# A change to a kernel

A Trainium2 kernel in raw Bass. Each change is traced through the code before it is run; then its result is given, and at the end why.

## The inputs

From the reference program:

~~~python
D_MODEL = 1024
BATCH = 1
SEQ = 512
DEPTH = 1
GRID_W = 64
CTX_LEN = 256
N_MOD = 6
EPS = 1e-6
SGU_WIDTH = 1024
SGU_GROUPS = 8
SGU_GROUP_DIM = SGU_WIDTH // SGU_GROUPS
CHUNK = 128
MLA_HEADS = 8
QK_NOPE = 128
QK_ROPE = 64
V_DIM = 128
Q_RANK = 256
KV_RANK = 128
ROPE_THETA = 10000.0
Q_BLOCK = 128
PEER_HEADS = 8
N_KEYS = 128
N_EXPERTS = N_KEYS * N_KEYS
PEER_QK = 256
PEER_HALF = PEER_QK // 2
TOPK_HALF = 16
PEER_TOPK = 16
PEER_BLOCK = 128
OFF_U = 0
OFF_V = OFF_U + SGU_WIDTH
OFF_Q = OFF_V + SGU_WIDTH
OFF_KV = OFF_Q + Q_RANK
OFF_KR = OFF_KV + KV_RANK
OFF_GA = OFF_KR + QK_ROPE
OFF_GB = OFF_GA + D_MODEL
IN_WIDTH = OFF_GB + D_MODEL
kernel_name = 'hybrid_sgu_mla_peer_dit_layer'
_drawn_inputs = setup_inputs
def setup_inputs(seed: int = 0) -> dict:
    key = jax.random.key(seed)
    ks = jax.random.split(key, 26)
    L, D = DEPTH, D_MODEL
    def nrm(k, shape, scale):
        return jax.random.normal(k, shape, jnp.float32) * scale
    def gain(k, shape):
        return 1.0 + 0.05 * jax.random.normal(k, shape, jnp.float32)
    return {
        'x': nrm(ks[0], (BATCH, SEQ, D), 1.0),
        'c': nrm(ks[1], (BATCH, D), 1.0),
        'ctx': nrm(ks[2], (BATCH, CTX_LEN, D), 1.0),
        'c_ctx': nrm(ks[3], (D,), 1.0),
        'w_mod': nrm(ks[4], (L, D, N_MOD * D), 0.5 * D ** -0.5),
        'b_mod': nrm(ks[5], (L, N_MOD * D), 0.02),
        'g_pre1': gain(ks[6], (L, D)),
        'g_post1': gain(ks[7], (L, D)),
        'g_pre2': gain(ks[8], (L, D)),
        'g_post2': gain(ks[9], (L, D)),
        'w_in': nrm(ks[10], (L, D, IN_WIDTH), D ** -0.5),
        'g_q': gain(ks[11], (L, Q_RANK)),
        'g_kv': gain(ks[12], (L, KV_RANK)),
        'w_uq': nrm(ks[13], (L, Q_RANK, MLA_HEADS * (QK_NOPE + QK_ROPE)), Q_RANK ** -0.5),
        'w_ukv': nrm(ks[14], (L, KV_RANK, MLA_HEADS * (QK_NOPE + V_DIM)), KV_RANK ** -0.5),
        'g_sgu': gain(ks[15], (L, SGU_WIDTH)),
        'w_s': nrm(ks[16], (L, SGU_GROUPS, CHUNK, CHUNK), CHUNK ** -0.5),
        'b_s': nrm(ks[17], (L, SGU_GROUPS, CHUNK), 0.02),
        'w_pa': nrm(ks[18], (L, SGU_WIDTH, D), SGU_WIDTH ** -0.5),
        'w_pb': nrm(ks[19], (L, MLA_HEADS * V_DIM, D), (MLA_HEADS * V_DIM) ** -0.5),
        'w_o': nrm(ks[20], (L, D, D), D ** -0.5),
        'w_pq': nrm(ks[21], (L, D, PEER_HEADS * PEER_QK), D ** -0.5),
        'k1': nrm(ks[22], (L, N_KEYS, PEER_HALF), PEER_HALF ** -0.5),
        'k2': nrm(ks[23], (L, N_KEYS, PEER_HALF), PEER_HALF ** -0.5),
        'u_exp': nrm(ks[24], (L, N_EXPERTS, D), D ** -0.5),
        'v_exp': nrm(ks[25], (L, N_EXPERTS, D), D ** -0.5),
    }
def setup_inputs(seed=0):
    import zlib
    import numpy as np
    out = dict(_drawn_inputs(seed))
    spreads = {}
    factors = {'g_post2': 3.786, 'g_q': 3.999}
    for name, (base, spread) in spreads.items():
        noise = np.random.default_rng([zlib.crc32(name.encode()), seed]).standard_normal(out[name].shape)
        drawn = base * np.exp(spread * noise) if base else spread * noise
        out[name] = jnp.asarray(drawn.astype(out[name].dtype))
    for name, factor in factors.items():
        out[name] = (out[name] * factor).astype(out[name].dtype)
    return out
~~~

## The kernel

This version passes the check below. Parts that the changes do not touch are left out, as marked.

~~~python
from contextlib import ExitStack, contextmanager
import numpy as np
import concourse.bass as bass
from concourse import mybir
F32 = mybir.dt.float32
F32R = mybir.dt.float32r
BF16 = mybir.dt.bfloat16
U32 = mybir.dt.uint32
I32 = mybir.dt.int32
ACT = mybir.ActivationFunctionType
ALU = mybir.AluOpType
AX = mybir.AxisListType
P = 128
D = 1024
KD = D // P
SEQ = 512
CTX = 256
NT = SEQ // P
# ... lines 19 to 33 left out
PH = 8
NK = 128
# ... lines 36 to 40 left out
STAGE = 32
# ... lines 42 to 46 left out
PARTS = ((0, 0), (0, 1), (1, 0))
class Link:
    def __init__(self, eng, sem):
        self.eng, self.sem, self.n, self.base = eng, sem, 0, 0
    def __call__(self, ins, turn=None):
        ins.then_inc(self.sem, 1)
        self.n += 1
        self.eng.wait_ge(self.sem, self.base + self.n)
        if turn is not None:
            self.eng.sem_inc(turn, 1)
    @contextmanager
    def loop(self, trips, per):
        start = self.base + self.n
        with self.eng.Fori(0, trips) as i:
            self.base, self.n = i * per + start, 0
            yield i
            assert self.n == per, (self.n, per)
        self.base, self.n = start + trips * per, 0
def col(i, n=1):
    return bass.ds(i, n)
def layer(nc, x, c, ctx_in, c_ctx, w_mod, b_mod, g_pre1, g_post1, g_pre2, g_post2, w_in, g_q, g_kv, w_uq, w_ukv,
# ... lines 68 to 78 left out
    with ExitStack() as top:
        sems = {}
        def sem(name):
            if name not in sems:
                sems[name] = top.enter_context(nc.semaphore(name))
            return sems[name]
        placed = {}
        SLOT = KD * CH * 4
        def sb(name, shape, dtype=F32, scope=top):
            placed[name] = -(-nc.sbuf_base // 32) * 32
            return scope.enter_context(nc.sbuf_tensor(name, shape, dtype))
        def over(name, base, shape, at=0, dtype=F32R):
            return nc.alloc_sbuf_tensor_at(name, shape, dtype, offset=placed[base] + at)
        x_sb = sb("x_sb", [P, NT, D])
# ... lines 93 to 98 left out
        rstd2 = sb("rstd2", [P, NT])
        mod2 = sb("mod2", [P, 2, KD])
        PS = top.enter_context(nc.psum_tensor("PS", [P, 8, CH], F32))
# ... lines 102 to 119 left out
        hT = sb("hT", [P, KD, SEQ], scope=late)
# ... lines 121 to 124 left out
        with ExitStack() as here:
            def tmp(name, shape, dtype=F32):
                return sb(name, shape, dtype, scope=here)
# ... lines 128 to 131 left out
            h_hl = [over("h_hi", "ctx_sb", [P, KD, SEQ]), over("h_lo", "hT", [P, KD, SEQ])]
# ... lines 133 to 161 left out
            J_U = J_V + 2 * NT + 2 + 4
            J_SGU = J_U + KD
            vec_in, x_in, ctx_in_s, tab_in = sem("vec_in"), sem("x_in"), sem("ctx_in"), sem("tab_in")
            full, read = sem("bank_full"), sem("bank_read")
            h_high, h_low, v_high, v_low, v_used, u_high, u_low = (sem(n) for n in ("h_high", "h_low", "v_high", "v_low", "v_used", "u_high", "u_low"))
            block = here.enter_context(nc.Block())
            @block.sync
            def _(sp):
                sp.wait_ge(vec_in, 7 * 16)
                load(sp, 0)
                sp.dma_start(x_sb[:, :, :], x[0].rearrange("(t p) d -> p t d", p=P)).then_inc(x_in, 16)
# ... lines 173 to 185 left out
                sp.wait_ge(full, J_KR)
# ... lines 187 to 196 left out
                sp.wait_ge(full, J_SGU)
# ... lines 198 to 200 left out
            def _(pool):
                nc.gpsimd.memset(ident[:, :], 0.0).then_inc(sem("ident_zero"), 1)
                nc.gpsimd.memset(eps[:, :], EPS).then_inc(sem("eps_set"), 1)
                pool.wait_ge(sem("ident_zero"), 1)
                nc.gpsimd.affine_select(out=ident[:, :], in_=ident[:, :], compare_op=ALU.not_equal, fill=1.0, base=0,
                                        pattern=[[-1, P]], channel_multiplier=1).then_inc(sem("ident_set"), 1)
                kr = chunk(pool, 4)[:, :, Q_RANK + KV_RANK:LATENT]
                for twin in range(2):
                    o = twin * ROPE
                    nc.gpsimd.tensor_copy(krw[:, :, 0, o:o + ROPE], kr).then_inc(sem("krw_set"), 1)
                    for half in range(2):
# ... lines 212 to 217 stand in the diff
                                (C_GQ, g_q[0]), (C_GKV, g_kv[0])):
                    v = src.rearrange("(r p) -> r p", p=P)
                    act.dma_start(rows[r0:r0 + v.shape[0], :], v).then_inc(vec_in, 16)
                link = Link(act, sem("act_link1"))
                job = 0
                def take(fn):
                    nonlocal job
                    act.wait_ge(full, job + 1)
# ... lines 226 to 238 left out
                nc.scalar.activation(root[:, :], ssq[:, :], ACT.Sqrt, bias=eps[:, :], scale=1.0 / D).then_inc(sem("root_x"), 1)
# ... lines 240 to 245 left out
                for k in range(0, KD, 2):
                    act.wait_ge(full, job + 1)
# ... lines 248 to 250 left out
                def v_hi(p):
# ... lines 252 to 256 left out
                    else:
                        act.wait_ge(full, J_V + NT)
                    nc.scalar.copy(v_piece[:, p % 2, 0, :, :], w[:, :, p % 2 * 2 * P:(p % 2 + 1) * 2 * P]).then_inc(v_high, 1)
                def u_hi(m):
# ... lines 261 to 263 left out
                    elif m < 4:
                        act.wait_ge(full, J_V + 2 * NT)
                    else:
                        act.wait_ge(full, J_U + m - 3)
# ... lines 268 to 313 left out
            def _(dve):
                link = Link(dve, sem("dve_link1"))
                dve.wait_ge(sem("root_x"), 1)
                link(nc.vector.reciprocal(rstd[:, :], root[:, :]))
                for t in range(NT):
                    nc.vector.tensor_scalar(xn[:, t, :], x_sb[:, t, :], rstd[:, t:t + 1], None, ALU.mult).then_inc(sem("xn_done"), 1)
                for t in range(NC):
                    nc.vector.tensor_scalar(cn[:, t, :], ctx_sb[:, t, :], rstd[:, NT + t:NT + t + 1], None, ALU.mult).then_inc(sem("xn_done"), 1)
# ... lines 322 to 324 left out
                nc.vector.tensor_tensor(mod1[:, :, :], mod_raw[:, :, :], bias, ALU.add).then_inc(sem("mod1_done"), 1)
                dve.wait_ge(sem("mod1_done"), 1)
                nc.vector.scalar_tensor_tensor(out=a1[:, :, :], in0=mod1[:, KD:2 * KD, :], scalar=1.0, in1=gain,
                                               op0=ALU.add, op1=ALU.mult).then_inc(sem("mod1_done"), 1)
                def v_lo(p):
                    dve.wait_ge(v_high, p + 1)
                    w = w_ring[:, slot_of[5 + p // 2], :, p % 2 * 2 * P:(p % 2 + 1) * 2 * P]
                    nc.vector.tensor_tensor(v_piece[:, p % 2, 1, :, :], w, v_piece[:, p % 2, 0, :, :].bitcast(F32), ALU.subtract).then_inc(v_low, 1)
                def u_lo(m):
                    dve.wait_ge(u_high, m + 1)
                    w = w_ring[:, slot_of[7 + m // 4], :, m % 4 * P:(m % 4 + 1) * P]
                    nc.vector.tensor_tensor(u_piece[:, m % 4, 1, :, :], w, u_piece[:, m % 4, 0, :, :].bitcast(F32), ALU.subtract).then_inc(u_low, 1)
# ... lines 337 to 341 left out
                for t in range(NT + NC):
                    if t < NT:
                        nc.vector.tensor_scalar(zq[:, t, 0:Q_RANK], zq[:, t, 0:Q_RANK], lrstd[:, 0, t:t + 1], None, ALU.mult).then_inc(sem("zn_done"), 1)
                    nc.vector.tensor_scalar(zq[:, t, Q_RANK:], zq[:, t, Q_RANK:], lrstd[:, 1, t:t + 1], None, ALU.mult).then_inc(sem("zn_done"), 1)
                for k in range(KD):
                    dve.wait_ge(h_high, k + 1)
                    nc.vector.tensor_tensor(h_hl[1][:, k, :], hT[:, k, :], h_hl[0][:, k, :].bitcast(F32), ALU.subtract).then_inc(h_low, 1)
                dve.wait_ge(tab_in, 80)
                dve.wait_ge(read, J_KR + 2)
                link(nc.vector.tensor_tensor(kr_raw[:, 0, :], kr_raw[:, 0, :], cos_sb[:, :], ALU.mult))
                link(nc.vector.tensor_tensor(kr_raw[:, 1, :], kr_raw[:, 1, :], sin_sb[:, :], ALU.mult))
                link(nc.vector.tensor_tensor(krT[:, 0:SEQ], kr_raw[:, 0, :], kr_raw[:, 1, :], ALU.add))
# ... lines 354 to 358 left out
                link(nc.vector.reciprocal(vrstd[:, :], vroot[:, :]))
                for t in range(NT):
                    nc.vector.scalar_tensor_tensor(out=xn[:, t, :], in0=xn[:, t, :], scalar=vrstd[:, t:t + 1], in1=gs_rep,
# ... lines 362 to 371 stand in the diff
                    sv = PS[:, (J_SGU + g) % 8].rearrange("p (n q) -> p n q", n=NT)
                    sv_b = junk[:, (g % 2) * CH:(g % 2 + 1) * CH].rearrange("p (n q) -> p n q", n=NT)
                    link(nc.vector.tensor_tensor(sv_b, sv, bs_rep[:, g, :].unsqueeze(1).to_broadcast([P, NT, P]), ALU.add))
                    nc.vector.tensor_tensor(o_aT[:, g, :], o_aT[:, g, :], junk[:, (g % 2) * CH:(g % 2 + 1) * CH], ALU.mult).then_inc(sem("sgu_done"), 1)
            @block.tensor
            def _(pe):
# ... lines 378 to 384 left out
                nc.tensor.transpose(bank()[:, 0:C_END], rows[:, :], ident[0:C_END, 0:C_END]).then_inc(full, 1)
                job += 1
                pe.wait_ge(sem("silu_done"), 1)
                for n in range(4):
# ... lines 389 to 393 left out
                    last.then_inc(full, 1)
# ... lines 395 to 398 left out
                last.then_inc(full, 1)
                job += 1
                pe.wait_ge(sem("xn_done"), NT)
                for k in range(KD):
# ... lines 403 to 407 left out
                    last.then_inc(full, 1)
                    job += 1
                pe.wait_ge(sem("xn_done"), NT + NC)
                for k in range(0, KD, 2):
# ... lines 412 to 415 left out
                    last.then_inc(full, 1)
# ... lines 417 to 499 left out
        with ExitStack() as here:
            def tmp(name, shape, dtype=F32):
                return sb(name, shape, dtype, scope=here)
# ... lines 503 to 530 left out
            block = here.enter_context(nc.Block())
# ... lines 532 to 542 left out
            def _(sp):
                sp.dma_start(cos_sb[:, :], rope_cos).then_inc(rep_in, 16)
                sp.dma_start(sin_sb[:, :], rope_sin).then_inc(rep_in, 16)
                for g, (seg, gain) in enumerate(((2, g_post1), (5, g_post2))):
                    sp.dma_start(gates[:, g, :], gain[0].partition_broadcast(P)).then_inc(rep_in, 16)
                    sp.dma_start(bmod_rep[:, g, :], b_mod[0][seg * D:(seg + 1) * D].partition_broadcast(P)).then_inc(rep_in, 16)
                def load_pair(h):
                    width = 2 * (NOPE + ROPE)
                    sp.dma_start(wq[:, :, :], w_uq[0].rearrange("(k p) n -> p k n", p=P)[:, :, bass.ds(h * width, width)]).then_inc(pair_in, 16)
                    width = 2 * (NOPE + VD)
                    sp.dma_start(wkv[:, :, :].rearrange("p h n -> p (h n)"), w_ukv[0][:, bass.ds(h * width, width)]).then_inc(pair_in, 16)
                load_pair(0)
                for n in range(FRONT + RING, MODS):
                    sp.wait_ge(w_used, 4 + n - FRONT - RING + 1)
                    load(sp, n)
                sp.wait_ge(mod_full, 5)
                load_merge(sp, 0)
                load_merge(sp, 1)
                with sp.Fori(1, HPAIRS) as h:
                    sp.wait_ge(proj_full, h * PROJ)
                    load_pair(h)
            @block.tensor
            def _(pe):
# ... lines 566 to 655 left out
            def _(act):
# ... lines 657 to 691 left out
            def _(dve):
# ... lines 693 to 701 left out
                for s in range(4):
# ... lines 703 to 705 left out
                    nc.vector.tensor_tensor(gates[:, g, part], bmod_rep[:, g, part], gates[:, g, part], ALU.mult).then_inc(mod_read, 1)
                dve.wait_ge(kr_high, 1)
                nc.vector.tensor_tensor(kr[1][:, :], krT[:, :], kr[0][:, :].bitcast(F32), ALU.subtract).then_inc(kr_low, 1)
                with link.loop(HPAIRS, 4 + 2 * PER) as h:
                    for job, (bank, part) in enumerate(proj_jobs()):
                        if job == 2:
# ... lines 712 to 716 left out
                            nc.vector.tensor_tensor(qr[:, 1, :], rot[:, 0, :], qr[:, 0, :].bitcast(F32), ALU.subtract).then_inc(rope_done, 1)
                        dve.wait_ge(proj_read, h * PROJ + (job + 1))
                        nc.vector.tensor_tensor(part(1), bank, part(0).bitcast(F32), ALU.subtract).then_inc(proj_low, 1)
                    def largest(n):
# ... lines 721 to 724 left out
                        nc.vector.tensor_scalar(neg_s[:, b, :], top_s[:, b, :], -SCALE, None, ALU.mult).then_inc(max_done, 1)
                    def low(n):
                        dve.wait_ge(pt_copied, h * PER + (n + 2))
                        at = slice(n % NT * P, (n % NT + 1) * P)
                        nc.vector.tensor_tensor(pT[:, 1, :, at], pt_bank(n), pT[:, 0, :, at].bitcast(F32), ALU.subtract).then_inc(pt_low, 1)
# ... lines 730 to 732 left out
                    def normalise(n):
# ... lines 734 to 736 left out
                        nc.vector.tensor_scalar(probs[:, b, :], probs[:, b, :], rden[:, b, :], None, ALU.mult).then_inc(probs_done, 1)
# ... lines 738 to 751 left out
        with ExitStack() as here:
            def tmp(name, shape, dtype=F32):
                return sb(name, shape, dtype, scope=here)
            src_hi = [tmp(f"{n}_hi", [P, KD, SEQ], F32R) for n in ("hT", "o_aT", "oT")]
            src = [[hi, over(f"{n}_lo", n, [P, KD, SEQ])] for hi, n in zip(src_hi, ("hT", "o_aT", "oT"))]
# ... lines 757 to 762 stand in the diff
            ysq = tmp("ysq", [P, 2, NT])
            yroot = tmp("yroot", [P, 2, NT])
            yrstd = tmp("yrstd", [P, 1, NT])
# ... lines 766 to 772 stand in the diff
                for n in range(2, 8):
                    sp.wait_ge(piece_low, 4 * (n - 1))
                    load_merge(sp, n)
                for h in range(2):
                    sp.wait_ge(piece_low, 4 * (7 + h))
                    sp.dma_start(w_ring[:, h], w_o_k[:, :, h * CH:(h + 1) * CH]).then_inc(wo_in[h], 16)
                sp.wait_ge(m_low, KD)
                sp.dma_start(x_sb[:, :, :], x[0].rearrange("(t p) d -> p t d", p=P)).then_inc(x_again, 16)
                for s in range(4):
                    if s % 2 == 0:
                        sp.wait_ge(y_full if s else y_half, NT)
                    sp.dma_start(w_ring[:, PQ_SLOT[s]], w_pq_k[:, :, s * CH:(s + 1) * CH]).then_inc(pq_in[s], 16)
            @block.tensor
            def _(pe):
# ... lines 787 to 813 left out
            def _(act):
# ... lines 815 to 844 left out
                for t in range(NT):
                    for kind in range(2):
# ... lines 847 to 851 left out
                        nc.scalar.activation(yroot[:, kind, t:t + 1], ysq[:, kind, t:t + 1], ACT.Sqrt, bias=eps[:, :], scale=1.0 / D).then_inc(root3, 1)
            @block.vector
            def _(dve):
                link = Link(dve, sem("dve_link3"))
                def low(g):
                    n, j = g // 4, g % 4
                    dve.wait_ge(piece_high, g + 1)
                    nc.vector.tensor_tensor(piece[:, j, 1, :, :], m_raw[:, n % 2, j, :, :], piece[:, j, 0, :, :].bitcast(F32), ALU.subtract).then_inc(piece_low, 1)
                def m_lo(n):
                    dve.wait_ge(m_high, n + 1)
                    nc.vector.tensor_tensor(m[1][:, n, :], mT[:, n, :], m[0][:, n, :].bitcast(F32), ALU.subtract).then_inc(m_low, 1)
                def wo_lo(h):
                    dve.wait_ge(wo_high, h + 1)
                    nc.vector.tensor_tensor(wo[1][:, h, :, :], w_ring[:, h], wo[0][:, h, :, :].bitcast(F32), ALU.subtract).then_inc(wo_low, 1)
                for j in range(4):
                    low(j)
                    if j != 1:
                        i = max(j - 1, 0)
                        for k in range(KD):
                            dve.wait_ge(src_high, i * KD + k + 1)
                            nc.vector.tensor_tensor(src[i][1][:, k, :], (hT, o_aT, oT)[i][:, k, :], src_hi[i][:, k, :].bitcast(F32), ALU.subtract).then_inc(src_low, 1)
                for n in range(8):
# ... lines 874 to 877 left out
                    for j in range(4):
                        if n < 7:
                            low(4 * (n + 1) + j)
                        if j >= 2:
# ... lines 882 to 885 left out
                            nc.vector.tensor_tensor(prod[:, j - 2, :], sig[:, n % 2, j - 2, :], PS[:, n % 2 * 4 + j, :], ALU.mult).then_inc(prod_done, 1)
                    dve.wait_ge(prod_done, 2 * n + 2)
                    nc.vector.tensor_tensor(mT[:, n, :], prod[:, 0, :], prod[:, 1, :], ALU.add).then_inc(m_done, 1)
# ... lines 889 to 891 left out
                dve.wait_ge(x_again, 16)
                for t in range(NT):
                    y = PS[:, 2 * t:2 * t + 2, :].rearrange("p b n -> p (b n)")
                    scaled = prod[:, :, :].rearrange("p b n -> p (b n)")
                    dve.wait_ge(root3, 2 * t + 1)
                    link(nc.vector.reciprocal(yrstd[:, 0, t:t + 1], yroot[:, 0, t:t + 1]))
                    if t:
                        dve.wait_ge(x1_done, t)
                    nc.vector.scalar_tensor_tensor(out=scaled, in0=y, scalar=yrstd[:, 0, t:t + 1], in1=gates[:, 0, :], op0=ALU.mult, op1=ALU.mult).then_inc(y_read, 1)
                    dve.wait_ge(y_read, t + 1)
# ... lines 902 to 907 stand in the diff
        hidden = top.enter_context(ExitStack())
        h2 = [sb(f"h2_{n}", [P, KD, SEQ], F32R, scope=hidden) for n in ("hi", "lo")]
        s_all = w_ring[:, 0:2].rearrange("p r k n -> p (r k n)").rearrange("p (t h k) -> p t h k", t=NT, h=2 * PH)
        u_raw = w_ring[:, 2:4].rearrange("p r k n -> p (r k n)").rearrange("p (r a d) -> p r a d", r=PAIRS, a=2)
        u_in = [sem(f"u_in{r}") for r in range(PAIRS)]
# ... lines 913 to 919 stand in the diff
            sp.dma_start(u_raw[:, q, :, :], u_v[:, bass.ds(pair * 2, 2), :]).then_inc(u_in[q], 16)
# ... lines 921 to 934 stand in the diff
            @block.sync
            def _(sp):
                sp.dma_start(k_sb[:, 0, :], k1[0]).then_inc(k_in, 16)
                sp.dma_start(k_sb[:, 1, :], k2[0]).then_inc(k_in, 16)
# ... lines 939 to 944 stand in the diff
                for k in range(KD):
# ... lines 946 to 952 stand in the diff
                        pe.wait_ge(q_read, n - 7)
                    if n == 8:
                        pe.wait_ge(k_in, 32)
                        for i in range(2):
                            last = nc.tensor.transpose(PS[:, 0, i * P:(i + 1) * P], k_sb[:, i, :], ident[:, :])
# ... lines 958 to 970 stand in the diff
                    if t >= 2:
                        pe.wait_ge(key_read, t - 1)
                    for n in range(2 * PH):
                        last = nc.tensor.matmul(PS[:, t % 2 * 4 + n // 4, n % 4 * NK:(n % 4 + 1) * NK], qT[:, n, t * P:(t + 1) * P], kT[:, n % 2, :], start=True, stop=True)
                    last.then_inc(key_full, 1)
            @block.scalar
            def _(act):
                def w_high(n):
                    c_, m = n // 4, n % 4
                    act.wait_ge(pq_in[c_], 16)
                    nc.scalar.copy(w_hl[0][:, m, :, :], w_ring[:, PQ_SLOT[c_], :, m * P:(m + 1) * P]).then_inc(whi_done, 1)
                w_high(0)
                for k in range(KD):
                    act.wait_ge(h2_full, k + 1)
                    nc.scalar.activation(h2[0][:, k, :], PS[:, k, :], ACT.Identity, bias=mod2[:, 0, k:k + 1], scale=mod2[:, 1, k:k + 1]).then_inc(h2_hi, 1)
                for n in range(1, 4):
                    w_high(n)
                for n in range(2 * PH):
                    if n == 8:
                        act.wait_ge(kt_full, 1)
                        nc.scalar.copy(kT[:, :, :], PS[:, 0, 0:2 * P].rearrange("p (i n) -> p i n", i=2)).then_inc(kt_read, 1)
                    act.wait_ge(q_full, n + 1)
                    nc.scalar.copy(qT[:, n, :], PS[:, n % 8, :]).then_inc(q_read, 1)
                    if n + 4 < 2 * PH:
                        w_high(n + 4)
                act.wait_ge(wlo_done, 16)
                for t in range(NT):
                    act.wait_ge(key_full, t + 1)
# ... lines 999 to 1016 stand in the diff
            def tmp(name, shape, dtype=F32):
                return sb(name, shape, dtype, scope=here)
            uT = [tmp(f"uT_{n}", [P, 2, KD, P], F32R) for n in ("hi", "lo")]
            a_out = tmp("a_out", [P, 2, 2, SEQ])
            s_cur = tmp("s_cur", [P, 2 * PH, NK])
            s_rest = tmp("s_rest", [P, 2 * PH, NK])
            best = tmp("best", [P, 2 * PH, TOP])
            best_i = tmp("best_i", [P, 2 * PH, TOP], U32)
            best_f = tmp("best_f", [P, 2 * PH, TOP])
            cand = s_cur[:, :, :].rearrange("p h k -> p (h k)").rearrange("p (h c) -> p h c", h=PH)
            cand_rest = s_rest[:, :, :].rearrange("p h k -> p (h k)").rearrange("p (h c) -> p h c", h=PH)
            picks = s_rest[:, :, :].rearrange("p h k -> p (h k)").rearrange("p (s a) -> p s a", a=TOP)
            top_v = tmp("top_v", [P, PH, TOP])
# ... lines 1030 to 1033 left out
            expo = tmp("expo", [P, PH, TOP])
            total = tmp("total", [P, PH])
            iota_i = tmp("iota_i", [P, NK], I32)
            iota_f = tmp("iota_f", [P, TOP])
# ... lines 1038 to 1043 stand in the diff
            ut_full, ut_hi, ut_lo = sem("ut_full"), sem("ut_hi"), sem("ut_lo")
            a_full, a_done, a_stored = sem("a_full"), sem("a_done"), [sem(f"a_stored{r}") for r in range(2)]
            s_cur_set, s_used, soft_in, soft_out, chosen_done = sem("s_cur_set"), sem("s_used"), sem("soft_in"), sem("soft_out"), sem("chosen_done")
            slot_full, slot_read, hot_done = sem("slot_full"), sem("slot_read"), sem("hot_done")
            w_full, w_read, w_stored = sem("wgt_full"), sem("wgt_read"), [sem(f"wgt_stored{r}") for r in range(2)]
            iota_set, turn = sem("iota_set"), sem("turn")
            LOW = -3.0e38
            block = here.enter_context(nc.Block())
            @block.sync
            def _(sp):
                with sp.Fori(0, NK // 2 // PAIRS - 1) as i:
# ... lines 1055 to 1060 stand in the diff
            @block.gpsimd
            def _(pool):
                nc.gpsimd.iota(iota_i[:, :], pattern=[[1, NK]], base=0, channel_multiplier=0).then_inc(iota_set, 1)
            CREDIT = HOTS
            @block.tensor
            def _(pe):
# ... lines 1067 to 1121 left out
            def _(act):
                act.sem_inc(a_done, CREDIT)
                act.sem_inc(w_read, CREDIT)
                for r in range(2):
                    act.sem_inc(a_stored[r], 16)
                    act.sem_inc(w_stored[r], 16)
# ... lines 1128 to 1133 left out
                def gelu(i, j):
                    s = j // 2 % 2
                    if j % 2 == 0:
                        act.wait_ge(a_stored[s], i * 64 + 16 * (j // 4) + 16)
                    act.wait_ge(a_full, i * 16 + (j + 1 + CREDIT))
                    nc.scalar.activation(a_out[:, s, j % 2, :], PS[:, 2 + j % 2, :], ACT.Gelu_apprx_tanh).then_inc(a_done, 1)
                    if j % 2:
                        act.wait_ge(a_done, i * 16 + (j + 1 + CREDIT))
                        act.dma_start(act_dram[:, bass.ds(i * 16 + (j - 1), 2), :], a_out[:, s, :, :]).then_inc(a_stored[s], 16)
# ... lines 1143 to 1159 left out
                def dense(i, more):
                    for j in range(16):
                        if j < 15 or more:
# ... lines 1163 to 1165 left out
                        if j % 4 == 0:
                            act.wait_ge(w_stored[s], (i - NT) * 32 + 16 * (j // 8) + 16)
                        for n in range(2):
                            c0 = (2 * (j % 4) + n) * TOK
                            act.wait_ge(w_full, (i - NT) * 32 + (2 * j + n + 1 + CREDIT))
# ... lines 1171 to 1176 stand in the diff
                    dense(i, True)
                dense(2 * NT - 1, False)
            @block.vector
            def _(dve):
                link = Link(dve, sem("dve_link5"))
# ... lines 1182 to 1184 left out
                def low(i, per, j):
# ... lines 1186 to 1188 left out
                    nc.vector.tensor_tensor(uT[1][:, r, part_of, :].rearrange("p k n -> p (k n)"), PS[:, half, :],
                                            uT[0][:, r, part_of, :].rearrange("p k n -> p (k n)").bitcast(F32), ALU.subtract).then_inc(ut_lo, 1)
                with link.loop(NT, 20) as t:
# ... lines 1192 to 1232 left out
                    nc.vector.tensor_tensor(expo[:, :, :], top_v[:, :, :], top_v[:, :, 0:1].to_broadcast([P, PH, TOP]), ALU.subtract).then_inc(soft_in, 1)
# ... lines 1234 to 1251 left out
                    nc.vector.tensor_tensor(chosen[:, col(t), 2, :].rearrange("p a (h k) -> p (a h) k", h=PH), expo[:, :, :],
                                            total[:, :].unsqueeze(2).to_broadcast([P, PH, TOP]), ALU.mult).then_inc(chosen_done, 1)
# ... lines 1254 to 1258 left out
                nc.vector.tensor_tensor(partT[:, 1, :], slotT[:, 2, :], partT[:, 0, :].bitcast(F32), ALU.subtract).then_inc(slot_read, 1)
                dve.wait_ge(slot_read, 1)
                with dve.Fori(0, (NK - HALF) // 4) as i:
                    for j in range(8):
# ... lines 1263 to 1265 left out
                        first = slotT[:, 0, bass.ds(i * (8 * TOK) + j * TOK, TOK)]
                        nc.vector.tensor_tensor(hot1[:, r, :, :], iota_k[:, :].unsqueeze(1).to_broadcast([P, TOK, NK]),
                                                first.unsqueeze(2).to_broadcast([P, TOK, NK]), ALU.is_equal)
                        for n in range(TOK):
                            at = bass.ds(i * (8 * TOK) + (j * TOK + n), 1)
                            for g in range(2):
                                last = nc.vector.tensor_scalar(hot2[:, r, n, g, :], iota_k[:, :], slotT[:, 1, at], partT[:, g, at].bitcast(F32), ALU.is_equal, ALU.mult)
                        last.then_inc(hot_done, 1)
        hidden.close()
# ... lines 1275 to 1281 stand in the diff
            g_f = tmp("g_f", [P, 2, SEQ])
            zsq = tmp("zsq", [P, NT])
# ... lines 1284 to 1309 stand in the diff
                sp.wait_ge(out_done, NT * 16)
            @block.tensor
            def _(pe):
                pe.sem_inc(pv_done, CREDIT)
                def parts_ready(i, j):
                    for s in (v_hi, v_lo, g_hi, g_lo):
                        pe.wait_ge(s, i * 4 + (j + 1))
                def products(j, t, start=False, stop=False):
                    for half in range(2):
                        for a, c_ in PARTS:
                            last = nc.tensor.matmul(PS[:, 2 * t + half, :], g_hl[a][:, j % 2, t * P:(t + 1) * P], v_hl[c_][:, j % 2, half * CH:(half + 1) * CH],
                                                    start=start and (a, c_) == PARTS[0], stop=stop and (a, c_) == PARTS[-1], skip_group_check=True)
                    return last
                def blocks(i, count=4, first=False):
                    for j in range(count):
                        parts_ready(i, j)
                        for t in range(NT):
                            last = products(j, t, start=first and j == 0)
                        last.then_inc(pv_done, 1)
                blocks(0, first=True)
                with pe.Fori(1, NK // 4 - 1) as i:
                    blocks(i)
                blocks(NK // 4 - 1, count=2)
                for j in (2, 3):
                    parts_ready(NK // 4 - 1, j)
                for t in range(NT):
                    products(2, t)
                    products(3, t, stop=True).then_inc(z_full, 1)
            @block.scalar
            def _(act):
                with act.Fori(0, NK // 8) as i:
                    for j in range(8):
                        if j % 4 == 0:
                            act.wait_ge(v_in[j // 4], i * 16 + 16)
                        act.wait_ge(pv_done, i * 8 + (j - 1 + CREDIT))
                        nc.scalar.copy(v_hl[0][:, j % 2, :], v_raw[:, j // 4, j % 4, :]).then_inc(v_hi, 1)
                        act.wait_ge(g_done, i * 8 + (j + 1))
                        nc.scalar.copy(g_hl[0][:, j % 2, :], g_f[:, j % 2, :]).then_inc(g_hi, 1)
                for t in range(NT):
                    act.wait_ge(z_full, t + 1)
                    y = PS[:, 2 * t:2 * t + 2, :].rearrange("p b n -> p (b n)")
                    nc.scalar.activation(zout[:, t, :], y, ACT.Square, accum_out=zsq[:, t:t + 1]).then_inc(z_sq, 1)
                    act.wait_ge(z_sq, t + 1)
                    nc.scalar.activation(zroot[:, t:t + 1], zsq[:, t:t + 1], ACT.Sqrt, bias=eps[:, :], scale=1.0 / D).then_inc(z_root, 1)
            @block.vector
            def _(dve):
                with dve.Fori(0, NK // 8) as i:
# ... lines 1357 to 1363 stand in the diff
                        dve.wait_ge(g_hi, i * 8 + (j + 1))
                        nc.vector.tensor_tensor(g_hl[1][:, j % 2, :], g_f[:, j % 2, :], g_hl[0][:, j % 2, :].bitcast(F32), ALU.subtract).then_inc(g_lo, 1)
                link = Link(dve, sem("dve_link6"))
                for t in range(NT):
                    dve.wait_ge(z_root, t + 1)
                    link(nc.vector.reciprocal(zrstd[:, t:t + 1], zroot[:, t:t + 1]))
                    y = PS[:, 2 * t:2 * t + 2, :].rearrange("p b n -> p (b n)")
                    link(nc.vector.scalar_tensor_tensor(out=zout[:, t, :], in0=y, scalar=zrstd[:, t:t + 1], in1=gates[:, 1, :], op0=ALU.mult, op1=ALU.mult))
                    nc.vector.tensor_tensor(x_sb[:, t, :], x_sb[:, t, :], zout[:, t, :], ALU.add).then_inc(z_out, 1)
# ... lines 1373 to 1396 left out
~~~

## The check

Each version is built for the chip and then run in the instruction-level simulator with its race detector on. The run must end, and the outputs must be finite and agree with the reference within bounds. A version can fail by a data race, a semaphore race, a deadlock, NaN or inf, wrong values, a read of memory that it has not written, or a refusal by the build. The simulator fills memory that was never written with NaN and refuses most reads of bytes that still belong to an earlier tile.

## Change 1, to the kernel above

~~~diff
--- before.py
+++ after.py
@@ -212,6 +212,9 @@
                         for part in range(2):
                             a, b = o + 32 * half + 16 * part, 32 * half + 16 * (1 - part)
                             nc.gpsimd.tensor_copy(krw[:, :, 1, a:a + 16], kr[:, :, b:b + 16]).then_inc(sem("krw_set"), 1)
+                pool.wait_ge(full, J_SGU)
+                for k in range(KD):
+                    nc.gpsimd.tensor_tensor(hT[:, k, :], h_hl[0][:, k, :].bitcast(F32), h_hl[1][:, k, :].bitcast(F32), ALU.add).then_inc(sem("h_whole"), 1)
             @block.scalar
             def _(act):
                 for r0, src in ((C_BMOD, b_mod[0]), (C_C, c[0]), (C_C + 8, c_ctx), (C_PRE1, g_pre1[0]), (C_PRE2, g_pre2[0]),
@@ -362,10 +365,6 @@
                                                    op0=ALU.mult, op1=ALU.mult).then_inc(sem("v_done"), 1)
                 for m in range(4, 8):
                     u_lo(m)
-                dve.wait_ge(full, J_SGU)
-                for k in range(KD):
-                    last = nc.vector.tensor_tensor(hT[:, k, :], h_hl[0][:, k, :].bitcast(F32), h_hl[1][:, k, :].bitcast(F32), ALU.add)
-                link(last)
                 for g in range(GROUPS):
                     dve.wait_ge(full, J_SGU + g + 1)
                     dve.wait_ge(read, J_SGU)
@@ -757,6 +756,7 @@
             piece = over("piece", "w_ring", [P, 4, 2, KD, P], 2 * SLOT)
             wo = [over("wo_hi", "w_ring", [P, 2, KD, CH], 2 * SLOT), over("wo_lo", "w_ring", [P, 2, KD, CH])]
             mT = x_sb[:, :, :].rearrange("p t d -> p (t d)").rearrange("p (k n) -> p k n", k=KD)
+            xn2 = over("xn2", "o_aT_hi", [P, NT, D], dtype=F32)
             m = src[0]
             sig = tmp("sig", [P, 2, 2, SEQ])
             prod = tmp("prod", [P, 2, SEQ])
@@ -766,7 +766,7 @@
             src_high, src_low, piece_high, piece_low = sem("src_high"), sem("src_low"), sem("piece_high"), sem("piece_low")
             wo_in, wo_high, wo_low, m_high, m_low = [sem(f"wo_in{r}") for r in range(2)], sem("wo_high"), sem("wo_low"), sem("m_high"), sem("m_low")
             sig_done, prod_done, m_done, y_half, y_full, y_read = sem("sig_done"), sem("prod_done"), sem("m_done"), sem("y_half"), sem("y_full"), sem("y_read")
-            ysq_done, root3, x1_done, x_again = sem("ysq_done"), sem("root3"), sem("x1_done"), sem("x_again")
+            ysq_done, root3, x1_done, x_again, xn2_done = sem("ysq_done"), sem("root3"), sem("x1_done"), sem("x_again"), sem("xn2_done")
             block = here.enter_context(nc.Block())
             @block.sync
             def _(sp):
@@ -902,6 +902,7 @@
                     nc.vector.tensor_tensor(x_sb[:, t, :], x_sb[:, t, :], scaled, ALU.add).then_inc(x1_done, 1)
                     dve.wait_ge(root3, 2 * t + 2)
                     link(nc.vector.reciprocal(rstd2[:, t:t + 1], yroot[:, 1, t:t + 1]))
+                    nc.vector.tensor_scalar(xn2[:, t, :], x_sb[:, t, :], rstd2[:, t:t + 1], None, ALU.mult).then_inc(xn2_done, 1)
         late.close()
         act_dram = nc.dram_tensor("act_dram", (P, NK, SEQ), F32).ap()
         wgt_dram = nc.dram_tensor("wgt_dram", (P, SEQ // STAGE, NK, STAGE), F32).ap()
@@ -913,7 +914,8 @@
         u_v = u_exp[0].rearrange("(p b) d -> p b d", p=P)
         v_v = v_exp[0].rearrange("(p b) d -> p b d", p=P)
         v_raw = w_ring[:, 2:4].rearrange("p r k n -> p (r k n)").rearrange("p (r a d) -> p r a d", r=2, a=4)
-        v_in = [sem(f"v_in{r}") for r in range(2)]
+        v_in, aw_in = [sem(f"v_in{r}") for r in range(2)], [sem(f"aw_in{r}") for r in range(2)]
+        w_first, AHEAD = sem("wgt_first"), 8
         def load_v(sp, n, r):
             sp.dma_start(v_raw[:, r, :, :], v_v[:, bass.ds(n * 4, 4), :]).then_inc(v_in[r], 16)
         def load_u(sp, pair, q):
@@ -921,14 +923,13 @@
         with ExitStack() as here:
             def tmp(name, shape, dtype=F32):
                 return sb(name, shape, dtype, scope=here)
+            w_hl = [tmp(f"w_{n}", [P, 4, KD, P], F32R) for n in ("hi", "lo")]
             qT = tmp("qT", [P, 2 * PH, SEQ])
-            w_hl = [tmp(f"w_{n}", [P, 4, KD, P], F32R) for n in ("hi", "lo")]
             k_sb = tmp("k_sb", [P, 2, P])
             kT = tmp("kT", [P, 2, NK])
-            h2_f = tmp("h2_f", [P, 2, SEQ])
-            xn2 = qT[:, 0:8, :].rearrange("p k n -> p (k n)").rearrange("p (t d) -> p t d", t=NT)
-            k_in, kt_full, kt_read, xn2_done = sem("k_in"), sem("kt_full"), sem("kt_read"), sem("xn2_done")
-            h2_full, h2_hi, h2_lo = sem("h2_full"), sem("h2_hi"), sem("h2_lo")
+            h2_f = tmp("h2_f", [P, 4, SEQ])
+            k_in, kt_full, kt_read = sem("k_in"), sem("kt_full"), sem("kt_read")
+            h2_full, h2_hi, h2_read, h2_lo = sem("h2_full"), sem("h2_hi"), sem("h2_read"), sem("h2_lo")
             whi_done, wlo_done, wsplit_used = sem("whi_done"), sem("wlo_done"), sem("wsplit_used")
             q_full, q_read, key_full, key_read = sem("q_full"), sem("q_read"), sem("key_full"), sem("key_read")
             block = here.enter_context(nc.Block())
@@ -939,6 +940,11 @@
                 sp.wait_ge(wlo_done, 2 * PH)
                 for q in range(PAIRS):
                     load_u(sp, q, q)
+            @block.gpsimd
+            def _(pool):
+                for k in range(KD):
+                    pool.wait_ge(h2_read, k + 1)
+                    nc.gpsimd.tensor_tensor(h2[1][:, k, :], h2_f[:, k % 4, :], h2[0][:, k, :].bitcast(F32), ALU.subtract).then_inc(h2_lo, 1)
             @block.tensor
             def _(pe):
                 pe.wait_ge(xn2_done, NT)
@@ -946,7 +952,26 @@
                     for t in range(NT):
                         last = nc.tensor.transpose(PS[:, k, t * P:(t + 1) * P], xn2[:, t, k * P:(k + 1) * P], ident[:, :])
                     last.then_inc(h2_full, 1)
-                for n in range(2 * PH):
+                def products(n, k, parts):
+                    for a, c_ in parts:
+                        last = nc.tensor.matmul(PS[:, n % 8, :], w_hl[a][:, n % 4, k, :], h2[c_][:, k, :],
+                                                start=k == 0 and (a, c_) == (0, 0), stop=k == KD - 1 and (a, c_) == (0, 1), skip_group_check=True)
+                    return last
+                for n in range(4):
+                    pe.wait_ge(h2_read, n + 1)
+                    pe.wait_ge(whi_done, n + 1)
+                    pe.wait_ge(wlo_done, n + 1)
+                    for k in range(KD):
+                        if n == 0:
+                            pe.wait_ge(h2_hi, k + 1)
+                        products(n, k, ((0, 0), (1, 0)))
+                for n in range(4):
+                    for k in range(KD):
+                        if n == 0:
+                            pe.wait_ge(h2_lo, k + 1)
+                        last = products(n, k, ((0, 1),))
+                    last.then_inc(q_full, 1)
+                for n in range(4, 2 * PH):
                     pe.wait_ge(whi_done, n + 1)
                     pe.wait_ge(wlo_done, n + 1)
                     if n >= 8:
@@ -958,13 +983,7 @@
                         last.then_inc(kt_full, 1)
                         pe.wait_ge(kt_read, 1)
                     for k in range(KD):
-                        if n == 0:
-                            pe.wait_ge(h2_lo, k + 1)
-                        if n < 8 and k == 0:
-                            pe.wait_ge(h2_lo, n + 1)
-                        for a, c_ in PARTS:
-                            last = nc.tensor.matmul(PS[:, n % 8, :], w_hl[a][:, n % 4, k, :], h2[c_][:, k, :],
-                                                    start=k == 0 and (a, c_) == PARTS[0], stop=k == KD - 1 and (a, c_) == PARTS[-1])
+                        last = products(n, k, ((0, 0), (1, 0), (0, 1)))
                     last.then_inc(q_full, 1)
                 pe.wait_ge(q_read, 2 * PH)
                 for t in range(NT):
@@ -999,18 +1018,16 @@
                     nc.scalar.copy(s_all[:, t, :, :].rearrange("p h k -> p (h k)"), PS[:, t % 2 * 4:t % 2 * 4 + 4, :].rearrange("p b n -> p (b n)")).then_inc(key_read, 1)
             @block.vector
             def _(dve):
-                for t in range(NT):
-                    nc.vector.tensor_scalar(xn2[:, t, :], x_sb[:, t, :], rstd2[:, t:t + 1], None, ALU.mult).then_inc(xn2_done, 1)
                 def w_low(n):
                     c_, m = n // 4, n % 4
                     dve.wait_ge(whi_done, n + 1)
                     nc.vector.tensor_tensor(w_hl[1][:, m, :, :], w_ring[:, PQ_SLOT[c_], :, m * P:(m + 1) * P], w_hl[0][:, m, :, :].bitcast(F32), ALU.subtract).then_inc(wlo_done, 1)
                 w_low(0)
-                link = Link(dve, sem("dve_link4"))
                 for k in range(KD):
                     dve.wait_ge(h2_hi, k + 1)
-                    link(nc.vector.tensor_scalar(h2_f[:, k % 2, :], PS[:, k, :], mod2[:, 1, k:k + 1], mod2[:, 0, k:k + 1], ALU.mult, ALU.add))
-                    nc.vector.tensor_tensor(h2[1][:, k, :], h2_f[:, k % 2, :], h2[0][:, k, :].bitcast(F32), ALU.subtract).then_inc(h2_lo, 1)
+                    if k >= 4:
+                        dve.wait_ge(h2_lo, k - 3)
+                    nc.vector.tensor_scalar(h2_f[:, k % 4, :], PS[:, k, :], mod2[:, 1, k:k + 1], mod2[:, 0, k:k + 1], ALU.mult, ALU.add).then_inc(h2_read, 1)
                 for n in range(1, 2 * PH):
                     w_low(n)
         with ExitStack() as here:
@@ -1038,6 +1055,7 @@
             iota_k = tmp("iota_k", [P, NK])
             slotT = s_cur[:, :, :].rearrange("p h k -> p (h k)").rearrange("p (a t) -> p a t", a=4)
             partT = s_rest[:, :, :].rearrange("p h k -> p (h k)").rearrange("p (a t) -> p a t", a=4).bitcast(F32R)
+            a_first = tmp("a_first", [P, 4, SEQ])
             hot1 = tmp("hot1", [P, HOTS, TOK, NK], F32R)
             hot2 = tmp("hot2", [P, HOTS, TOK, 2, NK], F32R)
             w_stage = w_ring[:, 0:2].rearrange("p r k n -> p (r k n)").rearrange("p (s b t) -> p s b t", s=2, b=NK)
@@ -1055,6 +1073,9 @@
                     for q in range(PAIRS):
                         sp.wait_ge(ut_full, i * (4 * PAIRS) + (4 * q + 4))
                         load_u(sp, i * PAIRS + (PAIRS + q), q)
+                for r in range(2):
+                    sp.wait_ge(a_stored[r], 16 + 16)
+                sp.dma_start(a_first[:, :, :], act_dram[:, 0:4, :]).then_inc(aw_in[0], 16)
                 for r in range(2):
                     sp.wait_ge(ut_full, 2 * NK - 4 * PAIRS + 8 * (r + 1))
                     load_v(sp, r, r)
@@ -1171,6 +1192,9 @@
                             nc.scalar.copy(w_stage[:, s, :, c0:c0 + TOK], PS[:, 4 + n, :].rearrange("p (t b) -> p b t", t=TOK)).then_inc(w_read, 1)
                         if j % 4 == 3:
                             act.wait_ge(w_read, (i - NT) * 32 + (2 * j + 2 + CREDIT))
+                            if j == 15 and not more:
+                                act.dma_start(wgt_dram[:, SEQ // STAGE - 1, 0:AHEAD, :], w_stage[:, s, 0:AHEAD, :]).then_inc(w_first, 16)
+                                continue
                             act.dma_start(wgt_dram[:, bass.ds((i - NT) * 4 + j // 4, 1), :, :].rearrange("p a b t -> p (a b t)"),
                                           w_stage[:, s, :, :].rearrange("p b t -> p (b t)")).then_inc(w_stored[s], 16)
                 with act.Fori(NT, 2 * NT - 1) as i:
@@ -1275,7 +1299,7 @@
         with ExitStack() as here:
             def tmp(name, shape, dtype=F32):
                 return sb(name, shape, dtype, scope=here)
-            a_raw = tmp("a_raw", [P, 2, 4, SEQ])
+            a_raw = [over("a_raw", "a_first", [P, 4, SEQ], dtype=F32), tmp("a_raw1", [P, 4, SEQ])]
             w_raw = tmp("w_raw", [P, 2, SEQ // STAGE, 4, STAGE])
             v_hl = [tmp(f"v_{n}", [P, 2, D], F32R) for n in ("hi", "lo")]
             g_hl = [tmp(f"g_{n}", [P, 2, SEQ], F32R) for n in ("hi", "lo")]
@@ -1284,26 +1308,32 @@
             zroot = tmp("zroot", [P, NT])
             zrstd = tmp("zrstd", [P, NT])
             zout = tmp("zout", [P, NT, D])
-            aw_in = [sem(f"aw_in{r}") for r in range(2)]
             v_hi, v_lo, g_done, g_hi, g_lo, pv_done = sem("v_hi"), sem("v_lo"), sem("g_done"), sem("g_hi"), sem("g_lo"), sem("pv_done")
             z_full, z_sq, z_root, z_out, out_done = sem("z_full"), sem("z_sq"), sem("z_root"), sem("z_out"), sem("out_done")
             block = here.enter_context(nc.Block())
             @block.sync
             def _(sp):
-                def load_aw(n, r):
-                    sp.dma_start(a_raw[:, r, :, :], act_dram[:, bass.ds(n * 4, 4), :]).then_inc(aw_in[r], 16)
+                def load_a(n, r):
+                    sp.dma_start(a_raw[r][:, :, :], act_dram[:, bass.ds(n * 4, 4), :]).then_inc(aw_in[r], 16)
+                def load_w(n, r):
                     sp.dma_start(w_raw[:, r, :, :, :], wgt_dram[:, :, bass.ds(n * 4, 4), :]).then_inc(aw_in[r], 16)
+                sp.wait_ge(w_stored[0], 16 + 16 * SEQ // STAGE // 2)
+                sp.wait_ge(w_stored[1], 16 + 16 * (SEQ // STAGE // 2 - 1))
+                sp.wait_ge(w_first, 16)
+                load_w(0, 0)
+                sp.dma_start(wgt_dram[:, SEQ // STAGE - 1, AHEAD:NK, :], w_stage[:, 1, AHEAD:NK, :]).then_inc(w_stored[1], 16)
                 for r in range(2):
                     sp.wait_ge(a_stored[r], 16 + 16 * NK // 4)
-                    sp.wait_ge(w_stored[r], 16 + 16 * SEQ // STAGE // 2)
-                load_aw(0, 0)
-                load_aw(1, 1)
+                load_a(1, 1)
+                load_w(1, 1)
+                sp.wait_ge(w_stored[1], 16 + 16 * SEQ // STAGE // 2)
                 with sp.Fori(1, NK // 8) as i:
                     for r in range(2):
                         sp.wait_ge(v_lo, i * 8 + (4 * r - 4))
                         sp.wait_ge(g_done, i * 8 + (4 * r - 4))
                         load_v(sp, i * 2 + r, r)
-                        load_aw(i * 2 + r, r)
+                        load_a(i * 2 + r, r)
+                        load_w(i * 2 + r, r)
                 for t in range(NT):
                     sp.wait_ge(z_out, t + 1)
                     sp.dma_start(out[0, t * P:(t + 1) * P, :], x_sb[:, t, :]).then_inc(out_done, 16)
@@ -1357,7 +1387,7 @@
                     for j in range(8):
                         if j % 4 == 0:
                             dve.wait_ge(aw_in[j // 4], i * 32 + 32)
-                        nc.vector.tensor_tensor(g_f[:, j % 2, :].rearrange("p (g t) -> p g t", t=STAGE), a_raw[:, j // 4, j % 4, :].rearrange("p (g t) -> p g t", t=STAGE),
+                        nc.vector.tensor_tensor(g_f[:, j % 2, :].rearrange("p (g t) -> p g t", t=STAGE), a_raw[j // 4][:, j % 4, :].rearrange("p (g t) -> p g t", t=STAGE),
                                                 w_raw[:, j // 4, :, j % 4, :], ALU.mult).then_inc(g_done, 1)
                         dve.wait_ge(v_hi, i * 8 + (j + 1))
                         nc.vector.tensor_tensor(v_hl[1][:, j % 2, :], v_raw[:, j // 4, j % 4, :], v_hl[0][:, j % 2, :].bitcast(F32), ALU.subtract).then_inc(v_lo, 1)
~~~

### Trace

1. Hunks in order.
 - Block 1: the `hT` recombination moves from DVE to Pool (`h_whole`).
 - Block 3: `xn2` is laid over `o_aT_hi` and written by DVE (`xn2_done`).
 - `aw_in` moves up; `w_first` and `AHEAD = 8` are new.
 - Block 4: `w_hl` precedes `qT`, `h2_f` gets 4 slots, Pool makes `h2[1]`, and PE runs n = 0..3 in two passes.
 - Block 5: `a_first` is loaded early, and the last `wgt_dram` store is split.
 - Block 6: `a_raw[0]` lies over `a_first`, the waits are reordered, and DVE indexing follows.

2. Pool `hT`. `pool.wait_ge(full, J_SGU)` precedes eight adds whose output has the same bytes as `h_lo` (`over("h_lo", "hT", ...)`), element for element. All operands are SBUF, legal for Pool. `full` at J_SGU means PE finished the U jobs that read h. The removed `link` ordered DVE only; the removed DVE wait is subsumed by `full, J_SGU + g + 1`. Readers of `hT` come in block 3, two block ends later. This closes.

3. Block 3 `xn2`. The write for t = 0 follows `dve.wait_ge(root3, 2)`, which follows PE's y for that tile, issued after the merge. `link(reciprocal)` orders `rstd2`. Sizes agree: NT·D·4 = 16384 = KD·SEQ·4.

4. Does block 4 overwrite `xn2` too early? Call B the base after `late.close()`. If `late` holds hT, o_aT and oT, `o_aT_hi` starts at B+65536 or higher. Block 4 has h2 to B+32768, `w_hl` to B+65536, `qT` to B+98304. Only `qT` then meets `xn2`, and ACT writes it after `q_full`, raised by a matmul issued after every transpose. The Trainium skill's TensorE page states that matmuls complete in program order. Other `late` tensors are left out, so a tail beyond `qT` cannot be excluded or shown.

5. Block 4 counts. PE n = 0 waits `h2_read >= 1`, then `h2_hi >= k+1`, so bank 0 has been read by both DVE and ACT. n = 3 waits `h2_read >= 4`. The second pass waits `h2_lo >= 8`, implying all `h2_read`, so banks 4 to 7 are free. `start` occurs at k = 0 (0,0), `stop` at k = 7 (0,1); one open group per bank. DVE k = 4 waits `h2_lo >= 1`, which Pool raises from `h2_read >= 1`: no cycle. At k = 7 it waits for 4. Pool's read of `h2[0]` is ordered through DVE's `h2_hi` wait. `w_high(1..3)` needs only `pq_in`, and slot 0 is rewritten after `q_full >= 1`. This closes.

6. `a_first`. The credit is 16; the first store on slot 0 (rows 0,1) and on slot 1 (rows 2,3) bring each `a_stored` to 32. The second store per slot is behind ACT's own wait for 32 (j = 4: 16+16). So 32 means rows 0..3 landed.

7. Split store. For i = 7, j = 15, s = 1. `w_first` covers b 0..7 of stage 15. `w_stored[0]` must reach 16+128 = 144, `w_stored[1]` 16+112 = 128, exactly the stores left. `load_w(0,0)` reads b 0..3 and `load_w(1,1)` b 4..7, disjoint from the SP store of b 8..127. SP then waits 144 on `w_stored[1]` before the loop loads b 8 onward. The staging is `w_ring[:, 0:2]`, untouched by `v_raw`.

8. Does `a_raw[0]` collide with block 6's tensors? Block 5 after h2 (32768): uT to 49152, a_out to 57344, s_cur and s_rest to 73728, three best tensors to 76800, and more before `a_first`, so `a_first` is at or above B+78900. Block 6: a_raw1 to 8192, w_raw to 24576, v_hl to 40960, g_hl to 49152, g_f to 53248, three small ones to 53344, zout to 69728. No collision there.

9. These addresses raise another question: `g_f` is B+49152..53248, exactly `a_out[:, 0]`. With the old 16384-byte `a_raw`, `g_f` sat 8192 higher and lay over s_cur. Who orders the last DMA reading `a_out[:, 0]` before DVE's first `g_f` write?

10. That DMA is i = 7, j = 13: `act.dma_start(act_dram[...], a_out[:, s, :, :]).then_inc(a_stored[s], 16)`, s = 13//2%2 = 0. It takes `a_stored[0]` from 512 to 16+512 = 528. The last printed slot 0 wait in `gelu` is j = 12: 7·64+48+16 = 512, before that store. SP's block 5 wait is 32. The only wait for 528 is `sp.wait_ge(a_stored[r], 16 + 16 * NK // 4)` in block 6.

11. In the old code that wait preceded `load_aw(0, 0)`, so `aw_in[0] >= 32` implied it. Now it follows `load_w(0, 0)`. DVE's first wait is `aw_in[0] >= 32`: 16 from `a_first`, 16 from `load_w(0,0)`, the latter behind only `w_stored` and `w_first`. DVE then writes `g_f[:, 0, :]`, B+49152..51200, not behind the wait for 528. The barrier at the block end does not wait for this ACT DMA's semaphore.

12. Does `w_first` imply the read ended? It is a later DMA from ACT. The Trainium skill's DMA page says completion is not FIFO per issuing engine and that the completion semaphore is the ordering an author has. It also says that inside one engine's queue a later completion implies earlier reads ended, so the chip may well be safe here; the semaphores do not record it.

13. Remaining block 6. `zout` overlaps a_out slot 1 but comes after all of `pv_done`, hence after `aw_in[1]`, loaded behind both `a_stored` waits. Loop reloads wait `g_done` 4, 8 and so on. These close. The block 5 space total cannot be formed.

14. One fault stands: the `g_f` write against the last `a_out[:, 0]` store, with no semaphore path. It does not depend on timing if the detector goes by semaphores. A credit for same-queue read order would hide it. The forecast is a data race.

Verdict before the run: it fails with a data race (chance of passing: 36 in 100).

### Result

The version read memory that it had not written, or went out of bounds.

~~~text
RuntimeError: Attempt to read data for sbuf tensor a_raw_8209 (id: 114) accessed memory that's potentially conflicting with
  - a_first (line 89, 
~~~

## Trying a fix

The message, cut after "line 89,", says that a read through `a_raw_8209` met bytes held as `a_first`. Line 89 is likely the allocation inside `sb`. In block 5 SP's DMA writes rows 0 to 3 through `a_first[:, :, :]`. Block 6 then makes a second tensor on that address, `over("a_raw", "a_first", ...)`, and no DMA writes through it before DVE's first `g_f` product at i = 0, j = 0 reads it. The change's new `a_raw` line set this off. A repair must write and read the data through one tensor. `xn2` already shows the form: an `over` tensor written in block 3 and read in block 4. Making the overlay in block 5 and loading through it keeps addresses and the early load; lengthening the life of `a_first` would move other tensors.

~~~diff
--- before.py
+++ after.py
@@ -1057,4 +1057,5 @@
             partT = s_rest[:, :, :].rearrange("p h k -> p (h k)").rearrange("p (a t) -> p a t", a=4).bitcast(F32R)
             a_first = tmp("a_first", [P, 4, SEQ])
+            a_raw0 = over("a_raw", "a_first", [P, 4, SEQ], dtype=F32)
             hot1 = tmp("hot1", [P, HOTS, TOK, NK], F32R)
             hot2 = tmp("hot2", [P, HOTS, TOK, 2, NK], F32R)
@@ -1076,5 +1077,5 @@
                 for r in range(2):
                     sp.wait_ge(a_stored[r], 16 + 16)
-                sp.dma_start(a_first[:, :, :], act_dram[:, 0:4, :]).then_inc(aw_in[0], 16)
+                sp.dma_start(a_raw0[:, :, :], act_dram[:, 0:4, :]).then_inc(aw_in[0], 16)
                 for r in range(2):
                     sp.wait_ge(ut_full, 2 * NK - 4 * PAIRS + 8 * (r + 1))
@@ -1300,5 +1301,5 @@
             def tmp(name, shape, dtype=F32):
                 return sb(name, shape, dtype, scope=here)
-            a_raw = [over("a_raw", "a_first", [P, 4, SEQ], dtype=F32), tmp("a_raw1", [P, 4, SEQ])]
+            a_raw = [a_raw0, tmp("a_raw1", [P, 4, SEQ])]
             w_raw = tmp("w_raw", [P, 2, SEQ // STAGE, 4, STAGE])
             v_hl = [tmp(f"v_{n}", [P, 2, D], F32R) for n in ("hi", "lo")]
~~~

The early DMA, the reloads and DVE's reads now share one tensor, so the name conflict should go. Addresses, counts and the space total stay as they were. The risk is the fault that the trace expected: `g_f` over `a_out[:, 0]` without a wait for 528. The wait on `w_first` comes from a later ACT store over the same 128 partitions, so ring order likely puts the earlier reads before it. That makes a pass more likely than not. Chance of passing: 75 in 100.

The patched version passed the check.

The pass confirms that one tensor for both the early load and DVE's read satisfies the check. Addresses, loads and waits are unchanged, so the program moves the same bytes as before and only the ownership check goes quiet; the early load is kept and nothing is given up. The patched version was not run on a chip. Line 89 can be counted in the printed code: it is the `return scope.enter_context(nc.sbuf_tensor(name, shape, dtype))` of `sb`.

## Why change 1 failed

The check's stated rule decides: most reads of bytes that still belong to an earlier tile are refused, whatever the addresses and waits, and the message shows that this read was. Before the change, `load_aw(0, 0)` wrote `a_raw` in the last block and DVE read that same tensor, so writer and reader always had one owner.

Only the checker objects. Both names start at `placed["a_first"]`, and the Trainium skill's DMA page says that data has landed once the full increment of 16 arrives. A chip would read the right rows (not run).

The trace in hindsight. Step 8 stopped short. Its address arithmetic found no collision, but it took `over("a_raw", "a_first", ...)` as a question of addresses alone. Step 6 checked only that the `a_first` load waits for its rows, and step 11 counted that load toward DVE's wait without asking whether `a_raw[0]` had been written. No step asked which name wrote the bytes that DVE reads at i = 0.

The two accesses of the forecast race, the `g_f` write and the last `a_out[:, 0]` store, are unchanged in the patched version, which cleared the race detector. The recount of the overlap (49152 to 53248) and of 528 against 512 agrees with the printed lines. The inference that the detector would object, which step 14 made its one standing fault, was false; which order it credits is not shown.

Step 12 already held the chip-side answer. Both stores run on ACT's queue over 128 partitions, so on 16 engines each. Within one ring a later packet's write comes after an earlier packet's read, so a full `w_first` leaves no earlier read of `a_out[:, 0]` open. SP waits for `w_first` before `load_w(0, 0)`, and DVE waits for that load through `aw_in[0]`. The close of step 12, that the semaphores do not record the order, is therefore false, and so is "with no semaphore path" in step 14.

To carry over. When a load is hoisted into an earlier block and its consumer reads through a second tensor overlaid on the same bytes, check that the bytes have been written through the tensor that reads them; equal addresses and correct waits do not satisfy this check.
